# A change to a kernel

A Trainium2 kernel in raw Bass. Each change is traced through the code before it is run; then its result is given, and at the end why.

## The inputs

From the reference program:

~~~python
D_MODEL = 1024
BATCH = 1
SEQ = 512
DEPTH = 1
GRID_W = 64
CTX_LEN = 256
EPS = 1e-6
N_MOD = 6
SSD_EXPAND = 2
D_SSD = SSD_EXPAND * D_MODEL
SSD_HEADDIM = 64
SSD_HEADS = D_SSD // SSD_HEADDIM
SSD_GROUPS = 4
SSD_HPG = SSD_HEADS // SSD_GROUPS
SSD_STATE = 128
SSD_CONV = 3
SSD_CHUNK = 128
D_BC = SSD_GROUPS * SSD_STATE
D_XBC = D_SSD + 2 * D_BC
DT_MIN = 1e-3
DT_MAX = 1e-1
ATT_HEADS = 16
ATT_KV_HEADS = 4
ATT_GROUP = ATT_HEADS // ATT_KV_HEADS
ATT_HEADDIM = 64
WINDOW = 128
ATT_BLOCK = 128
D_Q = ATT_HEADS * ATT_HEADDIM
D_KV = ATT_KV_HEADS * ATT_HEADDIM
ROPE_BASE = 10000.0
D_FF = 2816
FFN_CONV = 3
N_BRANCH = 2
Z0 = 0
XBC0 = Z0 + D_SSD
DT0 = XBC0 + D_XBC
Q0 = DT0 + 2 * SSD_HEADS
K0 = Q0 + D_Q
V0 = K0 + D_KV
G0 = V0 + D_KV
D_IN = G0 + N_BRANCH * D_MODEL
CHUNK = 64
MEM_LEN = 256
NEG = -1e30
FOX_HEAD_DIM = 64
D_FOX = 3 * D_MODEL // 4
FOX_HEADS = D_FOX // FOX_HEAD_DIM
Q_BLOCK = 128
D_S5 = 3 * D_MODEL // 4
S5_GROUP = 16
S5_GROUPS = D_S5 // S5_GROUP
def setup_inputs(seed=0):
    out = dict(first_inputs(seed))
    for name, value in second_inputs(seed + 1).items():
        if name != "x":
            out[name + "_2"] = value
    return out
def setup_inputs(seed=0):
    import zlib
    import numpy as np
    out = dict(_drawn_inputs(seed))
    spreads = {}
    factors = {'ctx': 3.76,
     'b_mod': 5.101,
     'norm1_g': 4.253,
     'norm2_g': 3.496,
     'ssd_conv_b': 8.0,
     'ssd_d': 51.156,
     'ssd_norm_g': 6.457,
     'att_sink': 8.0,
     'ffn_conv_b': 8.0,
     'g_norm_2': 8.0,
     'g_mem_norm_2': 8.0,
     'g_final_2': 8.349,
     'b_merge_2': 41.701,
     'lam_re_2': 64.0,
     'lam_im_2': 64.0,
     'log_step_2': 62.712,
     's5_b_re_2': 64.0,
     's5_b_im_2': 64.0,
     's5_c_re_2': 64.0,
     's5_c_im_2': 64.0,
     'b_glu_2': 64.0}
    for name, (base, spread) in spreads.items():
        noise = np.random.default_rng([zlib.crc32(name.encode()), seed]).standard_normal(out[name].shape)
        drawn = base * np.exp(spread * noise) if base else spread * noise
        out[name] = __import__('jax').numpy.asarray(drawn.astype(out[name].dtype))
    for name, factor in factors.items():
        out[name] = (out[name] * factor).astype(out[name].dtype)
    return out
~~~

## The kernel

This version passes the check below. Parts that the changes do not touch are left out, as marked.

~~~python
from contextlib import ExitStack
import numpy as np
import concourse.bass as bass
from concourse import mybir
ALU = mybir.AluOpType
ACT = mybir.ActivationFunctionType
F32 = mybir.dt.float32
F32R = mybir.dt.float32r
BF16 = mybir.dt.bfloat16
AXX = mybir.AxisListType.X
P = 128
EPS = 1e-6
L = 512
# ... lines 14 to 36 left out
    def wait_ge(self, points):
        for name, v in points:
            if self.seen.get(name, 0) < v:
                self.seen[name] = v
                self.e.wait_ge(self.sems[name], v)
    def here(self):
        return [self.recent]
class Signal:
    def __init__(self, table, sems, sem, name, engine=None, by=1):
        sems[name] = sem
        self.table, self.sem, self.name, self.engine, self.by, self.n = table, sem, name, engine, by, 0
    def mark(self, *events):
        self.n += self.by
        if self.engine is not None:
            self.engine.recent = (self.name, self.n)
        for k in events:
            self.table.points.setdefault(k, []).append((self.name, self.n))
        return self.sem, self.by
    def so_far(self):
        return [(self.name, self.n)]
class Ring:
    def __init__(self, table, name, slots):
        self.table, self.name, self.slots, self.i = table, name, slots, 0
        self.users = [None] * len(slots)
    def take(self, use):
        k = self.i % len(self.slots)
        self.i += 1
        before, self.users[k] = self.users[k], use
        self.table.slots[self.name, use] = self.slots[k]
        return self.slots[k], before
# ... lines 67 to 73 left out
def merge(*tasks):
    whole = [sum(c for c, _ in t) for t in tasks]
    at, done, out = [0] * len(tasks), [0.0] * len(tasks), []
    while any(a < len(t) for a, t in zip(at, tasks)):
        _, i = min((done[i], i) for i, t in enumerate(tasks) if at[i] < len(t))
        cost, steps = tasks[i][at[i]]
        out += steps
        done[i] += cost / whole[i]
        at[i] += 1
    return out
CHUNKS = {0: [4, 5, 0, 1, 2], 1: [5, 4, 3, 2, 1]}
def ssd_steps(g):
    t = [(1.5, [("xt", g, 4), ("xt", g, 5)])]
    t.append((3.0, [("xt", g, c) for c in range(4)]))
    t.append((1.0, [("bt", g)]))
# ... lines 89 to 102 stand in the diff
            lead = []
        else:
            t.append((1.0, [("keep", g, c)]))
    return t
def xbc_steps(g):
    out, tail = [], []
    for i in range(6):
        out.append((8.5 if i < 5 else 5.5, tail + [("xbc", g, i)]))
        tail = [("conv", g, i)]
    return out + [(0.0, tail)]
# ... lines 113 to 129 left out
def window_steps():
    def shape(i):
# ... lines 132 to 189 left out
def powers_ops():
    ops = [("a", "first", 0)] + [("a", "double", k) for k in (1, 2, 4)] + [("a", "turn", 0)]
    ops += [("z8", "phase", i) for i in range(3)]
    for tab in ("z8", "q8"):
        ops.append((tab, "first", 0))
# ... lines 195 to 197 left out
N_POW = len(powers_ops())
def order():
    o = [("init",), ("norm1",)]
# ... lines 201 to 207 stand in the diff
    o += [("a2",)] + sum((s for _, s in z_steps(3)), []) + [("yrms",), ("fence", "ssd"), ("rope",)]
    o += [("q", 8), ("q", 9), ("kswap",)] + [("q", m) for m in range(8)]
    o += merge(window_steps(), gate_steps())
# ... lines 211 to 271 left out
    w, m, kt, _, _ = g
# ... lines 273 to 287 left out
        for _, _, split in self.blocks:
# ... lines 289 to 296 left out
def program(nc, A, out, plan, before):
    ctx = ExitStack()
    with ctx:
        table, sems = Table(), {}
        def signal(name, engine=None, by=1):
            return Signal(table, sems, ctx.enter_context(nc.semaphore(name)), name, engine, by)
        def at(*event):
            return before.points[event] if before else []
        def slot(ring, use):
            return before.slots[ring, use] if before else 0
        def take(engine, ring, use):
            k, user = ring.take(use)
            if user is not None:
                engine.wait_ge(at("free", ring.name, user))
            return k
        PE, ACTE, DVE, POOL, SP = (Engine(e, sems, n) for e, n in (
            (nc.tensor, "PE"), (nc.scalar, "ACT"), (nc.vector, "DVE"), (nc.gpsimd, "POOL"), (nc.sync, "SP")))
        FOUR = (PE, ACTE, DVE, POOL)
        gemm_done, mod_done, sums_done, turned = (signal(n, PE) for n in ("gemm_done", "mod_done", "sums_done", "turned"))
        ssd_done, scores_done, mixed, s5_done = (signal(n, PE) for n in ("ssd_done", "scores_done", "mixed", "s5_done"))
        w_high, x_high, a_moved, a_func, a_step = (signal(n, ACTE) for n in ("w_high", "x_high", "a_moved", "a_func", "a_step"))
# ... lines 318 to 324 stand in the diff
                                       "spill_out", "s5_in", "x_back", "o_out", "k_out", "k_in", "y5_in"))
        u_out = [signal(f"u_out{i}", by=16) for i in range(2)]
        y5_out = [signal(f"y5_out{i}", by=16) for i in range(2)]
        u_in = [signal(f"u_in{i}", by=16) for i in range(3)]
        def sbuf(name, shape, kb, dt=F32):
            return nc.alloc_sbuf_tensor_at(name, shape, dt, offset=384 + int(kb * 1024))
        cursor = [40 * 1024]
        def small(name, shape, dt=F32):
            n = int(np.prod(shape[1:])) * (2 if dt == BF16 else 4)
# ... lines 334 to 354 left out
        def C(name):
# ... lines 356 to 371 left out
        CTs = [sbuf(f"CTs{i}", [P, L], 117 + 13 * i) for i in (0, 1)]
        xsc_ = sbuf("xsc_", [P, 4, LC], 132)
        xtok = sbuf("xtok", [P, 6, 512], 136)
        Btok = sbuf("Btok", [P, 6, 128], 148)
# ... lines 376 to 387 stand in the diff
        csm, wdec, etot = sbuf("csm", [P, 6, 64], 219), sbuf("wdec", [P, 6, 64], 220.5), sbuf("etot", [P, 6, 64], 222)
        csd = A["csd"]
        kT = sbuf("kT", [P, 2, LT], 106)
# ... lines 391 to 475 left out
        def bank(use, ring, wide=1):
# ... lines 477 to 483 left out
            table.slots["bank", use] = b
            return b
        def bank_of(use):
            return slot("bank", use)
        def heads(x):
            return x.rearrange("p (r q) -> p r q", q=64)
# ... lines 490 to 495 stand in the diff
            n = i // 4
            lo, hi = max(n - 1, 0), min(n + 1, 3)
            nw = hi - lo + 1
            return n, i % 4, lo, hi, nw, 512 - nw * 128, nw * 128 + 256
        sq_ring = Ring(table, "sq", [0, 1])
        sq1_ring = Ring(table, "sq1", [0, 1])
        sqm_ring = Ring(table, "sqm", [0, 1])
# ... lines 503 to 512 left out
        def tensor_program():
# ... lines 514 to 576 left out
            for s in plan.order:
# ... lines 578 to 592 left out
                elif k == "dt":
# ... lines 594 to 601 left out
                    elif s[1] == 2:
                        b5, b6, b7 = (bank(("cum", i), (b,)) for i, b in enumerate((5, 6, 7)))
                        PE.wait_ge(at("log decay"))
                        e.matmul(wide6(b5)[:, :, 0:32], C("trif"), la[:, :, 0:32], start=True, stop=True)
                        e.matmul(wide6(b6)[:, :, 32:64], C("trib"), la[:, :, 32:64], start=True, stop=True)
                        e.matmul(wide6(b7), ones, la[:, :, :], start=True, stop=True).then_inc(*ssd_done.mark(("cumulated",)))
                    else:
                        b = bank("csturn", (3,))
                        PE.wait_ge(at("step weights"))
                        for c in range(4):
                            last = e.transpose(ps[0:64, b, c * 128:c * 128 + 128], csm[:, c, :], ident)
                        last.then_inc(*turned.mark(("sums turned",)))
# ... lines 614 to 637 left out
                elif k == "cb":
# ... lines 639 to 641 left out
                    for c in range(4):
                        t = slice(c * 128, (c + 1) * 128)
                        last = e.matmul(ps[:, b, t], BTs[g % 2][:, t], CTs[g % 2][:, t], start=True, stop=True)
                    last.then_inc(*ssd_done.mark(("cb", g)))
                elif k == "out":
                    _, g, c = s
                    b = bank(s, (5,))
                    PE.wait_ge(at("E", g, c))
                    for d in (0, 1):
                        PE.wait_ge(at("C scaled", g, c, d))
                        PE.wait_ge(at("entering", g, d, c))
# ... lines 653 to 661 stand in the diff
                elif k == "yrms":
                    rms("y")
                elif k == "rms":
# ... lines 665 to 682 left out
                elif k == "q":
# ... lines 684 to 689 left out
                    e.matmul(ps[:, b, :], C("perm"), x, start=True, stop=True).then_inc(*scores_done.mark(("permuted", m)))
# ... lines 691 to 815 left out
                elif k == "mpt":
# ... lines 817 to 821 left out
                    last.then_inc(*turned.mark(("mp turned", h, kb), *[("mP read", h)] * (kb == 1)))
# ... lines 823 to 835 left out
        def scalar_program():
# ... lines 837 to 847 left out
            def square(n, k, x, ring, buf, T):
                i = take(ACTE, ring, (n, k))
                e.activation(buf[:, i, 0:T], x, ACT.Square).then_inc(*a_func.mark(("square", n, k)))
            def root(n):
                _, r, tmp, T, _ = NORM[n]
                for t0 in range(0, T, L):
                    t1 = min(t0 + L, T)
                    ACTE.wait_ge(at("mean square", n, t0))
                    e.activation(tmp[:, 0, t0:t1], r[:, t0:t1], ACT.Sqrt).then_inc(*a_func.mark(("root", n, t0)))
            def high_part(x, k, src, *made):
                ACTE.wait_ge(list(made))
                dst = PAIR[x][0](k)
                e.copy(as_time(dst) if len(src.shape) == 3 else dst, src).then_inc(*x_high.mark(("high part", x, k)))
            def softplus(n, x, u, w, o):
                ACTE.wait_ge(at("abs", n))
                e.activation(u, u, ACT.Exp, scale=-1.0).then_inc(*a_func.mark(("exp abs", n)))
                ACTE.wait_ge(at("one plus", n))
# ... lines 865 to 876 stand in the diff
                last = e.activation(dst, S, ACT.Exp, bias=sm[:, 1:2], scale=scale, accum_out=sm[:, 2:3])
                if sink is None:
                    last.then_inc(*a_func.mark(event, drained))
                else:
                    last.then_inc(*a_func.mark(drained))
                    e.activation(sm[:, 3:4], sink, ACT.Exp, bias=sm[:, 1:2]).then_inc(*a_func.mark(event))
            for t, s in enumerate(plan.order):
                k = s[0]
                split_high(plan.upto[t])
                if k == "init":
                    ACTE.wait_ge(at("constants"))
                    e.activation(tmp16[:, :], V("c", 0, 16), ACT.Tanh, scale=0.5).then_inc(*a_func.mark(("tanh c",)))
# ... lines 889 to 897 left out
                elif k == "dt":
# ... lines 899 to 903 left out
                    elif s[1] == 1:
                        e.activation(rows[:, 64:128], rows[:, 64:128], ACT.Exp).then_inc(*a_func.mark(("a",)))
                        softplus("dt", flat(dt_), flat(csm), flat(wdec), flat(etot))
                    elif s[1] == 2:
                        ACTE.wait_ge(at("to end"))
                        e.activation(etot[:, :, :], wide6(bank_of(("cum", 2))), ACT.Exp).then_inc(
                            *a_func.mark(("chunk decay",), ("out of", ("cum", 2))))
                        ACTE.wait_ge(at("to end clamped"))
# ... lines 912 to 918 stand in the diff
                    m, cols = gemm_of(src)[1], gemm_of(src)[4]
                    for t0, t1 in cols:
                        key = (g, i, t0 > 0)
                        dst = (xsl[g % 2][:, i, :] if t0 == 0 else xsc_[:, i, :]) if i < 4 else BTs[g % 2][:, t0:t1] if i == 4 else CTs[g % 2][:, :]
                        ACTE.wait_ge(at("gemm", src, t0))
                        if g >= 2:
                            ACTE.wait_ge(at("group read", g - 2))
# ... lines 926 to 928 left out
                        taps(("x",) + key, ps[:, bank_of((src, t0)), 0:t1 - t0], t1 - t0, m, CW, dst)
                        j = take(ACTE, sq_ring, ("conv",) + key)
                        ACTE.wait_ge(at("taps", "x", *key))
# ... lines 932 to 940 stand in the diff
                            ACTE.wait_ge(at("y", g - 1, 3))
                        e.copy(xtok[:, c, :], ps[:, bank_of(s), :]).then_inc(*a_moved.mark(("x turned out", g, c), ("out of", s)))
                elif k == "bt":
                    g = s[1]
                    for c0, c1 in ((0, 4), (4, 6)):
                        ACTE.wait_ge(at("b turned", g, c0))
                        if g:
                            ACTE.wait_ge(at("y", g - 1, 3))
                        e.copy(Btok[:, c0:c1, :].rearrange("p a b -> p (a b)"), ps[:, bank_of(("bt", g, c0)), 0:(c1 - c0) * 128]).then_inc(
# ... lines 950 to 967 stand in the diff
                    i = take(ACTE, sq_ring, s)
                    ACTE.wait_ge(at("gemm", src, 0))
                    e.activation(sq[:, i, :], ps[:, bank_of((src, 0)), :], ACT.Tanh, scale=0.5).then_inc(*a_func.mark(("tanh z", m)))
                    ACTE.wait_ge(at("y gated", m))
                    e.activation(sq[:, i, :], yg[:, j, :], ACT.Square).then_inc(*a_func.mark(("y squared", m)))
                    e.activation(yg[:, j, :], yg[:, j, :], ACT.Copy, scale=V("sg", m)).then_inc(*a_step.mark())
                    ACTE.wait_ge(ACTE.here())
                    e.dma_start(A["ysc"][:, m, :], yg[:, j, :]).then_inc(*y_out.mark(("y stored", m)))
                elif k == "tmout":
                    _, name, q, c = s
                    if name == "w_v":
                        ACTE.wait_ge(at("group read", 2))
# ... lines 980 to 983 left out
                elif k == "kout":
                    m = s[1]
                    ACTE.wait_ge(at("group read", 2))
# ... lines 987 to 994 left out
                elif k == "fence":
# ... lines 996 to 1002 left out
                    if s[1] == "ssd":
                        ACTE.wait_ge(at("y stored", 15))
# ... lines 1005 to 1227 left out
        def vector_program():
# ... lines 1229 to 1240 left out
            def after_last():
                DVE.wait_ge(DVE.here())
# ... lines 1243 to 1393 left out
            for t, s in enumerate(plan.order):
                k = s[0]
                split_low(plan.upto[t])
                if k == "init":
                    DVE.wait_ge(at("constants"))
                    e.tensor_copy(maskb[:, 0, :], ident).then_inc(*v_made.mark())
                    e.tensor_copy(maskb[:, 1:3, :].rearrange("p a b -> p (a b)"), cst[:, 512:768]).then_inc(*v_made.mark(("bf16 masks",)))
# ... lines 1401 to 1404 left out
                    e.tensor_scalar(cs_[:, :], cs_[:, :], 0.5, None, ALU.mult).then_inc(*v_made.mark(("silu c",)))
# ... lines 1406 to 1409 left out
                elif k == "norm1":
# ... lines 1411 to 1414 left out
                    for j in range(8):
                        e.tensor_tensor(xin[:, j, :], xin[:, j, :], rstd1[:, :], ALU.mult).then_inc(*v_made.mark(("x normed", j)))
                elif k == "mod":
                    m = s[1]
                    DVE.wait_ge(at("modulation", m))
                    e.tensor_tensor(modS[:, m:m + 1, :], ps[:, bank_of(s), 0:2].rearrange("p (m s) -> p m s", s=2),
                                    V("bmod", m).unsqueeze(2).to_broadcast([P, 1, 2]), ALU.add).then_inc(
                        *v_moved.mark(("out of", s), ("mod", m)))
                elif k == "h1":
# ... lines 1424 to 1430 left out
                    e.tensor_scalar(v[:, 0:L], xin[:, j, 0:L], A1[:, j, 0:1], modS[:, j, 0:1], ALU.mult, ALU.add).then_inc(*v_made.mark())
# ... lines 1432 to 1434 left out
                elif k == "dt":
                    if s[1] == 1:
                        DVE.wait_ge(at("dt turned"))
                        e.tensor_tensor(dt_[:, :, :], wide6(bank_of("dtok")), rows[:, 0:64].unsqueeze(1).to_broadcast([P, 6, 64]), ALU.add).then_inc(
# ... lines 1439 to 1442 left out
                        e.scalar_tensor_tensor(out=la[:, :, :], in0=dt_[:, :, :], scalar=-1.0,
                                               in1=rows[:, 64:128].unsqueeze(1).to_broadcast([P, 6, 64]), op0=ALU.mult, op1=ALU.mult).then_inc(
                            *v_step.mark(("log decay",)))
                    elif s[1] == 2:
                        DVE.wait_ge(at("cumulated"))
                        for i, h in ((0, slice(0, 32)), (1, slice(32, 64))):
                            e.tensor_copy(csm[:, :, h], wide6(bank_of(("cum", i)))[:, :, h]).then_inc(*v_moved.mark(("out of", ("cum", i))))
                        after_last()
                        e.tensor_tensor(wdec[:, :, :], wide6(bank_of(("cum", 2))), csm[:, :, :], ALU.subtract).then_inc(*v_step.mark(("to end",)))
                        after_last()
                        e.tensor_scalar(flat(wdec), flat(wdec), 0.0, None, ALU.min).then_inc(*v_step.mark(("to end clamped",)))
                        DVE.wait_ge(at("decay to end"))
                        e.tensor_tensor(wdec[:, :, :], wdec[:, :, :], dt_[:, :, :], ALU.mult).then_inc(*v_step.mark(("step weights",)))
# ... lines 1456 to 1461 stand in the diff
                    m, cols = gemm_of(src)[1], gemm_of(src)[4]
                    for t0, t1 in cols:
                        key = (g, i, t0 > 0)
                        dst = (xsl[g % 2][:, i, :] if t0 == 0 else xsc_[:, i, :]) if i < 4 else BTs[g % 2][:, t0:t1] if i == 4 else CTs[g % 2][:, :]
                        taps(("x",) + key, ps[:, bank_of((src, t0)), 0:t1 - t0], t1 - t0, m, CW, dst, ("out of", (src, t0)))
                        th = sq[:, slot("sq", ("conv",) + key), 0:t1 - t0]
                        DVE.wait_ge(at("tanh", "x", *key))
                        e.scalar_tensor_tensor(out=dst, in0=th, scalar=1.0, in1=dst, op0=ALU.add, op1=ALU.mult).then_inc(
                            *v_made.mark(("x",) + key, ("free", "sq", ("conv",) + key)))
                elif k == "xt":
                    _, g, c = s
                    if c % 2:
# ... lines 1474 to 1476 left out
                        e.tensor_copy(xtok[:, c, :], ps[:, bank_of(s), :]).then_inc(*v_moved.mark(("x turned out", g, c), ("out of", s)))
                elif k == "state":
# ... lines 1479 to 1481 left out
                    if n == 0:
                        DVE.wait_ge(at("sums stored"))
                        DVE.wait_ge(at("state", g, d, n))
                        e.tensor_copy(dst, ps[:, bank_of(s), :]).then_inc(*v_moved.mark(("out of", s)))
                    else:
                        c, h0 = CHUNKS[d][n], d * 32 + g * 8
                        last = st0[:, :] if n == 1 else st[:, d, use - 1 if d == 0 else use + 1, :]
                        DVE.wait_ge(at("chunk decay"))
                        DVE.wait_ge(at("out of", ("state", g, d, n - 1)))
                        e.tensor_tensor(heads(stt_[:, :]), heads(last), head_scale(etot[:, c, h0:h0 + 8]), ALU.mult).then_inc(*v_step.mark())
# ... lines 1492 to 1495 left out
                        e.tensor_tensor(dst, stt_[:, :], ps[:, bank_of(s), :], ALU.add).then_inc(
                            *v_moved.mark(("entering", g, d, use), ("out of", s)))
                elif k == "cbm":
# ... lines 1499 to 1534 stand in the diff
                        DVE.wait_ge(at("y stored", 4 * g - 1))
                    DVE.wait_ge(at("y", g, c))
                    for j in range(4):
                        e.scalar_tensor_tensor(out=yg[:, j, c * 128:(c + 1) * 128], in0=xsl[g % 2][:, j, c * 128:(c + 1) * 128],
                                               scalar=V("dsk", 4 * g + j), in1=ps[:, bank_of(("out", g, c)), j * 128:(j + 1) * 128],
                                               op0=ALU.mult, op1=ALU.add).then_inc(
                            *v_moved.mark(*[("out of", ("out", g, c))] * (j == 3), *[("group read", g), ("y kept", g)] * (c == 3 and j == 3)))
                elif k == "zgate":
                    m = s[1]
                    src, j = ("z", m), m % 4
                    z = sq[:, slot("sq", s), :]
# ... lines 1546 to 1548 left out
                    e.tensor_tensor(yg[:, j, :], yg[:, j, :], z, ALU.mult).then_inc(*v_made.mark(("y gated", m)))
                    DVE.wait_ge(at("y squared", m))
                    if m == 0:
                        e.tensor_copy(acc[:, :], z).then_inc(*v_made.mark(("free", "sq", s), ("sum so far", "y", m)))
# ... lines 1553 to 1556 left out
                elif k == "a2":
                    DVE.wait_ge(at("mod", 47))
                    e.tensor_scalar(A2[:, :], modS[:, 32:40, 0], 1.0, None, ALU.add).then_inc(*v_made.mark())
                    after_last()
                    e.tensor_tensor(A2[:, :], A2[:, :], V("g2", 0, 8), ALU.mult).then_inc(*v_made.mark(("a2",)))
                elif k == "yrms":
                    rstd_of("y", 0.25 / 2048)
                    after_last()
                    e.tensor_scalar(rstd[:, :], rstd[:, :], 0.25, None, ALU.mult).then_inc(*v_made.mark())
# ... lines 1566 to 1576 left out
                elif k == "q":
# ... lines 1578 to 1588 left out
                    e.tensor_tensor(dst, dst, rt[:, i, :], ALU.add).then_inc(*v_made.mark(("rotated", m), ("free", "raw", m)))
# ... lines 1590 to 1850 left out
                    e.tensor_tensor(yf[:, m, :], x, yf[:, m, :], ALU.mult).then_inc(*v_made.mark(("free", "sq", src)))
# ... lines 1852 to 1867 left out
                    e.tensor_tensor(ym[:, h, :], x, ps[:, bank_of(s), :], ALU.mult).then_inc(*v_made.mark(("out of", s), ("free", "sq", src)))
# ... lines 1869 to 1898 left out
                elif k == "join":
# ... lines 1900 to 1902 left out
                    e.tensor_tensor(a, a, c, ALU.add).then_inc(*v_step.mark(("free", "gr", (2, m))))
                    if m >= 2:
                        DVE.wait_ge(at("free", "join", m - 2))
# ... lines 1906 to 1920 left out
        def pool_program():
# ... lines 1922 to 1924 left out
            def split_low(upto):
                while low[0] < min(upto, len(plan.blocks)):
# ... lines 1927 to 1931 left out
                    POOL.wait_ge(at("high", p))
                    e.tensor_tensor(wlo[:, i, 0:n], raww[:, p % RAWS, 0:n], whi[:, i, 0:n].bitcast(F32), ALU.subtract).then_inc(
                        *p_wlow.mark(("split", p), ("raw free", p)))
            def after_last():
                POOL.wait_ge(POOL.here())
            def low_part(x, k, src, *events):
                POOL.wait_ge(at("high part", x, k))
                l, h = PAIR[x][1](k), PAIR[x][0](k).bitcast(F32)
                if len(src.shape) == 3:
                    l, h = as_time(l), as_time(h)
                e.tensor_tensor(l, src, h, ALU.subtract).then_inc(*p_xlow.mark(("pair", x, k), *events))
            for t, s in enumerate(plan.order):
                k = s[0]
                split_low(plan.upto[t])
                if k == "state":
                    _, g, d, n = s
                    c, h0 = CHUNKS[d][n], d * 32 + g * 8
                    i = take(POOL, xw_ring, (g, d, n))
                    POOL.wait_ge(at("step weights"))
# ... lines 1951 to 1962 stand in the diff
                        POOL.wait_ge(at("x spilled"))
                        POOL.wait_ge(at("token major", "w_mv", 1, 1))
                        for j in range(8):
                            POOL.wait_ge(at("pair", "H", j))
                    else:
                        others(POOL, s[1])
# ... lines 1969 to 1978 left out
                elif k == "memh":
                    j = s[1]
                    POOL.wait_ge(at("pair", "pr", 21))
# ... lines 1982 to 1986 left out
                elif k == "s5tab":
# ... lines 1988 to 1993 left out
                    POOL.wait_ge(at("factor powers"))
                    POOL.wait_ge(at("B bar"))
                    if m:
                        POOL.wait_ge(at("B turned", m - 1, 1))
# ... lines 1998 to 2001 left out
                    e.tensor_tensor(o(0), o(0), tmp, ALU.subtract).then_inc(*p_step.mark(("B powers", m, 0)))
# ... lines 2003 to 2011 left out
                    POOL.wait_ge(at("phase powers"))
                    if m >= 2:
                        POOL.wait_ge(at("turns read", m - 2))
# ... lines 2015 to 2020 left out
                    e.tensor_tensor(r(0), r(0), tmp, ALU.subtract).then_inc(*p_step.mark())
# ... lines 2022 to 2026 left out
                    for q in (0, 1):
                        e.tensor_copy(magm[:, m % 2, q, :, 1:64], pk_[:, 4, n].unsqueeze(2).to_broadcast([P, 4, 63])).then_inc(
# ... lines 2029 to 2044 left out
        def sync_program():
# ... lines 2046 to 2055 left out
            def load_weights(upto):
                while loaded[0] < min(upto, len(plan.blocks)):
# ... lines 2058 to 2060 left out
                    if p >= RAWS:
                        SP.wait_ge(at("raw free", p - RAWS))
                    e.dma_start(raww[:, p % RAWS, 0:n], piece(key)).then_inc(*w_in[p % RAWS].mark(("landed", p)))
            for t, s in enumerate(plan.order):
                k = s[0]
                if k == "init":
                    e.dma_start(vc[:, :], A["vecs"]).then_inc(*const_in.mark())
                    e.dma_start(xin[:, :, 0:L], A["xT"]).then_inc(*x_in.mark())
# ... lines 2069 to 2074 stand in the diff
                elif k == "memload":
                    SP.wait_ge(at("product", 21))
                    e.dma_start(hm[:, :, :], A["memT"]).then_inc(*mem_in.mark(("memory in",)))
                elif k == "spill":
                    SP.wait_ge(at("x3", 7))
                    e.dma_start(A["xsc"], X[:, :, :]).then_inc(*spill_out.mark(("x spilled",)))
                elif k == "s5load":
                    others(SP, "two")
                    SP.wait_ge(at("x spilled"))
# ... lines 2084 to 2086 left out
                elif k == "u":
                    m = s[1]
                    SP.wait_ge(at("u", m))
                    e.dma_start(A["ud"][m].rearrange("g c t j -> (g c) (t j)"), uT[:, m % 2, :]).then_inc(*u_out[m % 2].mark(("u stored", m)))
                elif k == "s5u":
                    m = s[1]
                    SP.wait_ge(at("u stored", m))
                    if m >= 3:
                        SP.wait_ge(at("s5 out", m - 3))
                    for t in range(8):
                        e.dma_start(u8[16 * t:16 * t + 16, m % 3, :].rearrange("c (g j) -> c g j", j=64),
                                    A["ud"][m, :, :, t, :].rearrange("g c j -> c g j")).then_inc(*u_in[m % 3].mark(*[("u in chunks", m)] * (t == 7)))
                elif k == "s5k":
                    m = s[1]
                    SP.wait_ge(at("kernel out", m))
                    e.dma_start(A["kd"][m], Kt[:, m % 2, :]).then_inc(*k_out.mark(("kernel stored", m)))
                    SP.wait_ge(at("kernel stored", m))
                    if m:
                        SP.wait_ge(at("s5 out", m - 1))
                    else:
                        SP.wait_ge(at("no kernel"))
# ... lines 2108 to 2111 left out
                elif k == "s5gelu":
                    m = s[1]
                    SP.wait_ge(at("s5 y", m))
# ... lines 2115 to 2118 left out
                elif k == "yin":
                    for h in range(12):
                        SP.wait_ge(at("fattended", h))
                    SP.wait_ge(at("y5 stored", 4) + at("y5 stored", 5))
                    e.dma_start(ysv[:, :, :], A["yd"].rearrange("m g c t j -> (g c) m (t j)")).then_inc(*y5_in.mark(("y5 back",)))
                elif k == "xback":
                    others(SP, "glu")
                    SP.wait_ge(at("y5 gated", 5))
                    e.dma_start(X2[:, :, :], A["xsc"]).then_inc(*x_back.mark(("x back",)))
                elif k == "store":
                    j = s[1]
                    SP.wait_ge(at("result", j))
# ... lines 2131 to 2140 left out
def kernel(**inputs):
# ... lines 2142 to 2229 left out
        _np.ones((128, 128)), _np.cos(ang), sgn * _np.sin(ang)], axis=1).astype(f)
    def build(plan, before):
        nc = _bacc.Bacc("TRN2", target_bir_lowering=False, num_devices=1, dynamic_dma_scratch_size=256)
# ... lines 2233 to 2239 stand in the diff
        return nc, program(nc, A, out, plan, before)
    plan = Plan()
    _, table = build(plan, None)
    nc, _ = build(plan, table)
# ... lines 2244 to 2246 left out
~~~

## The check

Each version is built for the chip and then run in the instruction-level simulator with its race detector on. The run must end, and the outputs must be finite and agree with the reference within bounds. A version can fail by a data race, a semaphore race, a deadlock, NaN or inf, wrong values, a read of memory that it has not written, or a refusal by the build. The simulator fills memory that was never written with NaN and refuses most reads of bytes that still belong to an earlier tile.

## Change 1, to the kernel above

~~~diff
--- before.py
+++ after.py
@@ -89,14 +89,15 @@
     for d in (0, 1):
         t += [(2.2, [("state", g, d, n)]) for n in range(5)]
     def weights(c):
-        out = [[("cbm", g, c), ("decay", g, c, 0)], [("decay", g, c, 1)], [("scale", g, c, 0)], [("scale", g, c, 1)]]
+        out = [[("cap", g, c, 0), ("decay", g, c, 0), ("cap", g, c, 1), ("decay", g, c, 1)], [("cbm", g, c), ("cscale", g, c, 0), ("cscale", g, c, 1)],
+               [("scale", g, c, 0)], [("scale", g, c, 1)]]
         return [(2.0, s) for s in out]
     w = weights(0)
-    w[0][1].insert(0, ("cb", g))
+    w[1][1].insert(0, ("cb", g))
     t += w
     lead = [("both", g, 0)]
     for c in range(4):
-        t.append((6.5, lead + [("out", g, c)]))
+        t.append((6.5, lead + [("out", g, c), ("load", 4 * g + c + 2)]))
         if c < 3:
             t += weights(c + 1)
             t.append((1.0, [("both", g, c + 1), ("keep", g, c)]))
@@ -201,7 +202,7 @@
     for k in range(8):
         o += [("mod", k), ("mod", 8 + k), ("h1", k)]
     o += merge([(8.0, [("dt", i)]) for i in range(4)], xbc_steps(0))
-    o += merge(ssd_steps(0), xbc_steps(1))
+    o += [("load", 0), ("load", 1)] + merge(ssd_steps(0), xbc_steps(1))
     o += merge(ssd_steps(1), alternate(z_steps(0) + xbc_steps(2), mod_steps(range(16, 26))))
     o += merge(ssd_steps(2), alternate(z_steps(1) + xbc_steps(3), mod_steps(range(26, 36))))
     o += merge(ssd_steps(3), alternate(z_steps(2) + kv_steps(), mod_steps(range(36, 48))))
@@ -318,7 +319,7 @@
         v_wlow, v_xlow, v_moved, v_made, v_step = (signal(n, DVE) for n in ("v_wlow", "v_xlow", "v_moved", "v_made", "v_step"))
         p_wlow, p_xlow, p_made, p_step = (signal(n, POOL) for n in ("p_wlow", "p_xlow", "p_made", "p_step"))
         w_in = [signal(f"w_in{i}", by=16) for i in range(RAWS)]
-        bc_in = [signal(f"bc_in{i}", by=16) for i in range(3)]
+        bc_in = [signal(f"bc_in{i}", by=16) for i in range(4)]
         y_back = [signal(f"y_back{i}", by=16) for i in range(4)]
         const_in, x_in, cs_out, y_out, rope_in, swap_in, x_again, mem_in, spill_out, s5_in, x_back, o_out, k_out, k_in, y5_in = (
             signal(n, by=16) for n in ("const_in", "x_in", "cs_out", "y_out", "rope_in", "swap_in", "x_again", "mem_in",
@@ -376,12 +377,10 @@
         dtT = sbuf("dtT", [64, LT], 151)
         st = sbuf("st", [P, 2, 4, 512], 151)
         st0 = sbuf("st0", [P, 512], 167)
-        csT = sbuf("csT", [64, L], 167)
+        csT, ecsT = sbuf("csT", [64, L], 167), sbuf("ecsT", [64, L], 169)
         stt_ = sbuf("stt_", [P, 512], 169)
-        csbc = sbuf("csbc", [P, 3, 8, 128], 171)
-        cbm = sbuf("cbm", [P, 2, 128], 183)
-        Ew = sbuf("Ew", [P, 3, 8, 128], 184)
-        Cs = sbuf("Cs", [P, 2, 8, 128], 196)
+        ec = sbuf("ec", [P, 4, 2, 8, 128], 171)
+        cbm = sbuf("cbm", [P, 2, 128], 203)
         xw = sbuf("xw", [P, 2, 512], 204)
         yg = sbuf("yg", [P, 4, L], 208)
         dt_, la = sbuf("dt_", [P, 6, 64], 216), sbuf("la", [P, 6, 64], 217.5)
@@ -490,6 +489,8 @@
         def head_scale(x):
             return x.unsqueeze(2).to_broadcast([P, 8, 64])
         flat = lambda x: x.rearrange("p a b -> p (a b)")
+        inner = lambda g, c, d: ec[:, 2 * (c % 2) + d, 0, :, :]
+        outer = lambda g, c, d: ec[:, 2 * (c % 2) + d, 1, :, :]
         wide6 = lambda b: ps[:, b, 0:384].rearrange("p (c h) -> p c h", h=64)
         xcols = lambda g, j, c: xsl[g % 2][:, j, c * 128:(c + 1) * 128] if c < 4 else xsc_[:, j, (c - 4) * 128:(c - 3) * 128]
         def window(i):
@@ -653,9 +654,9 @@
                     for r in range(8):
                         o = ps[(r % 2) * 64:(r % 2) * 64 + 64, b, (r // 2) * 128:(r // 2 + 1) * 128]
                         h = slice(r * 64, r * 64 + 64)
-                        e.matmul(o, xtok[:, c, h], Ew[:, c % 2, r, :], start=True, stop=False)
-                        e.matmul(o, st[:, 0, c, h], Cs[:, 0, r, :], start=False, stop=False)
-                        last = e.matmul(o, st[:, 1, c, h], Cs[:, 1, r, :], start=False, stop=True)
+                        e.matmul(o, xtok[:, c, h], inner(g, c, 0)[:, r, :], start=True, stop=False)
+                        e.matmul(o, st[:, 0, c, h], outer(g, c, 0)[:, r, :], start=False, stop=False)
+                        last = e.matmul(o, st[:, 1, c, h], outer(g, c, 1)[:, r, :], start=False, stop=True)
                     last.then_inc(*ssd_done.mark(("y", g, c), *[("group read", g)] * (c == 3)))
                 elif k == "tm":
                     token_major(s)
@@ -865,12 +866,6 @@
                 e.activation(o, w, ACT.Ln).then_inc(*a_func.mark(("ln", n)))
             def taps(key, psum, T, m, names, dst):
                 e.activation(dst, psum, ACT.Identity, bias=V(names[3], m), scale=V(names[1], m)).then_inc(*a_func.mark(("middle tap",) + key))
-            def load_sums(g, c, d):
-                i = take(ACTE, bc_ring, (g, c, d))
-                ACTE.wait_ge(at("sums stored"))
-                e.dma_start(csbc[:, i, :, :], csd[d, g * 8:g * 8 + 8, c * 128:(c + 1) * 128].unsqueeze(0).to_broadcast([P, 8, 128])).then_inc(
-                    *bc_in[i].mark(("sums", g, c, d)))
-            bc_ring = Ring(table, "bc", [0, 1, 2])
             CW, FW = ("cw0", "cw1", "cw2", "cb"), ("fw0", "fw1", "fw2", "fb")
             def exp_row(dst, S, sm, scale, sink, event, ready, drained):
                 ACTE.wait_ge(ready)
@@ -912,7 +907,12 @@
                         e.activation(wdec[:, :, :], wdec[:, :, :], ACT.Exp).then_inc(*a_func.mark(("decay to end",)))
                     else:
                         ACTE.wait_ge(at("sums turned out"))
-                        e.dma_start(csd.rearrange("d h t -> (d h) t"), csT[:, :]).then_inc(*cs_out.mark(("sums stored",)))
+                        e.dma_start(csd[0].rearrange("d h t -> (d h) t"), csT[:, :]).then_inc(*cs_out.mark())
+                        e.activation(ecsT[:, :], csT[:, :], ACT.Exp).then_inc(*a_func.mark(("exp sums",)))
+                        ACTE.wait_ge(at("exp sums"))
+                        e.dma_start(csd[1].rearrange("d h t -> (d h) t"), ecsT[:, :]).then_inc(*cs_out.mark(("sums stored",)))
+                        ACTE.wait_ge(at("step clamped"))
+                        e.activation(la[:, 0:4, :], la[:, 0:4, :], ACT.Ln).then_inc(*a_func.mark(("log step",)))
                 elif k == "conv":
                     _, g, i = s
                     src = ("xbc", g, i)
@@ -932,9 +932,6 @@
                         e.activation(sq[:, j, 0:t1 - t0], dst, ACT.Tanh).then_inc(*a_func.mark(("tanh", "x") + key))
                 elif k == "xt":
                     _, g, c = s
-                    if c == 4:
-                        load_sums(g, 0, 0)
-                        load_sums(g, 0, 1)
                     if c % 2 == 0:
                         ACTE.wait_ge(at("x turned", g, c))
                         if g:
@@ -950,18 +947,13 @@
                             *a_moved.mark(("b rows", g), ("out of", ("bt", g, c0))))
                 elif k == "decay":
                     _, g, c, d = s
-                    i = slot("bc", (g, c, d))
-                    ACTE.wait_ge(at("sums", g, c, d))
-                    if c:
-                        ACTE.wait_ge(at("y", g, c - 1))
-                    elif g:
-                        ACTE.wait_ge(at("y", g - 1, 3))
-                    e.activation(Cs[:, d, :, :], csbc[:, i, :, :], ACT.Exp).then_inc(*a_func.mark(("exp sums", g, c, d), ("free", "bc", (g, c, d))))
-                    E = Ew[:, 2 if d else c % 2]
-                    ACTE.wait_ge(at("differences", g, c, d))
-                    e.activation(E, E, ACT.Exp).then_inc(*a_func.mark(("decays", g, c, d)))
-                    if c < 3:
-                        load_sums(g, c + 1, d)
+                    E = inner(g, c, d)
+                    ACTE.wait_ge(at("capped", g, c, d))
+                    ACTE.wait_ge(at("step in the exponent"))
+                    for r in range(8):
+                        h = d * 32 + g * 8 + r
+                        last = e.activation(E[:, r, :], E[:, r, :], ACT.Exp, bias=la[:, c, h:h + 1])
+                    last.then_inc(*a_func.mark(("decays", g, c, d)))
                 elif k == "zgate":
                     m = s[1]
                     src, j = ("z", m), m % 4
@@ -1456,6 +1448,9 @@
                     elif s[1] == 3:
                         DVE.wait_ge(at("sums turned"))
                         e.tensor_copy(csT[:, :], ps[0:64, bank_of("csturn"), :]).then_inc(*v_moved.mark(("sums turned out",), ("out of", "csturn")))
+                        e.tensor_scalar(la[:, 0:4, :], dt_[:, 0:4, :], 1e-30, None, ALU.max).then_inc(*v_step.mark(("step clamped",)))
+                        DVE.wait_ge(at("log step"))
+                        e.tensor_tensor(la[:, 0:4, :], la[:, 0:4, :], csm[:, 0:4, :], ALU.subtract).then_inc(*v_step.mark(("step in the exponent",)))
                 elif k == "conv":
                     _, g, i = s
                     src = ("xbc", g, i)
@@ -1499,36 +1494,35 @@
                     _, g, c = s
                     cb = ps[:, bank_of(("cb", g)), c * 128:(c + 1) * 128]
                     DVE.wait_ge(at("cb", g))
+                    if c:
+                        DVE.wait_ge(at("weighted", g, c - 1, 1))
+                    elif g:
+                        DVE.wait_ge(at("weighted", g - 1, 3, 1))
                     e.tensor_tensor(cbm[:, 0, :], cb, C("trif"), ALU.mult).then_inc(*v_moved.mark())
                     e.tensor_tensor(cbm[:, 1, :], cb, C("trib"), ALU.mult).then_inc(
                         *v_moved.mark(("masked", g, c), *[("out of", ("cb", g))] * (c == 3)))
-                elif k == "decay":
+                elif k == "cap":
                     _, g, c, d = s
-                    i, E = slot("bc", (g, c, d)), Ew[:, 2 if d else c % 2]
+                    h0 = d * 32 + g * 8
                     DVE.wait_ge(at("sums", g, c, d))
-                    if d == 0 and c >= 2:
-                        DVE.wait_ge(at("y", g, c - 2))
-                    elif d == 0 and g:
-                        DVE.wait_ge(at("y", g - 1, c + 2))
-                    elif d and (c or g):
-                        DVE.wait_ge(at("E", g, c - 1) if c else at("E", g - 1, 3))
-                    for r in range(8):
-                        h = d * 32 + g * 8 + r
-                        e.tensor_scalar(E[:, r, :], csbc[:, i, r, :], csm[:, c, h:h + 1], 0.0, ALU.subtract, ALU.min).then_inc(
-                            *v_step.mark(*[("differences", g, c, d), ("free", "bc", (g, c, d))] * (r == 7)))
+                    e.tensor_tensor(inner(g, c, d), inner(g, c, d), csm[:, c, h0:h0 + 8].unsqueeze(2).to_broadcast([P, 8, 128]), ALU.min).then_inc(
+                        *v_step.mark(("capped", g, c, d)))
+                elif k == "cscale":
+                    _, g, c, d = s
+                    DVE.wait_ge(at("x", g, 5, False))
+                    DVE.wait_ge(at("sums", g, c, d))
+                    e.tensor_tensor(outer(g, c, d), outer(g, c, d), CTs[g % 2][:, c * 128:(c + 1) * 128].unsqueeze(1).to_broadcast([P, 8, 128]),
+                                    ALU.mult).then_inc(*v_made.mark(("C scaled", g, c, d), *[("group read", g)] * (c == 3)))
                 elif k == "scale":
                     _, g, c, d = s
-                    E = Ew[:, 2 if d else c % 2]
                     DVE.wait_ge(at("decays", g, c, d))
                     DVE.wait_ge(at("masked", g, c))
-                    for r in range(8):
-                        h = d * 32 + g * 8 + r
-                        e.scalar_tensor_tensor(out=E[:, r, :], in0=E[:, r, :], scalar=dt_[:, c, h:h + 1], in1=cbm[:, d, :],
-                                               op0=ALU.mult, op1=ALU.mult).then_inc(*v_step.mark())
+                    e.tensor_tensor(inner(g, c, d), inner(g, c, d), cbm[:, d, :].unsqueeze(1).to_broadcast([P, 8, 128]), ALU.mult).then_inc(
+                        *v_step.mark(("weighted", g, c, d)))
                 elif k == "both":
                     _, g, c = s
-                    after_last()
-                    e.tensor_tensor(Ew[:, c % 2, :, :], Ew[:, c % 2, :, :], Ew[:, 2, :, :], ALU.add).then_inc(*v_made.mark(("E", g, c)))
+                    DVE.wait_ge(at("weighted", g, c, 0) + at("weighted", g, c, 1))
+                    e.tensor_tensor(inner(g, c, 0), inner(g, c, 0), inner(g, c, 1), ALU.add).then_inc(*v_made.mark(("E", g, c)))
                 elif k == "keep":
                     _, g, c = s
                     if g:
@@ -1951,12 +1945,6 @@
                     POOL.wait_ge(at("x turned out", g, c))
                     e.tensor_tensor(heads(xw[:, i, :]), heads(xtok[:, c, :]), head_scale(wdec[:, c, h0:h0 + 8]), ALU.mult).then_inc(
                         *p_made.mark(("xw", g, d, n)))
-                elif k == "decay":
-                    _, g, c, d = s
-                    POOL.wait_ge(at("x", g, 5, False))
-                    POOL.wait_ge(at("exp sums", g, c, d))
-                    e.tensor_tensor(Cs[:, d, :, :], Cs[:, d, :, :], CTs[g % 2][:, c * 128:(c + 1) * 128].unsqueeze(1).to_broadcast([P, 8, 128]),
-                                    ALU.mult).then_inc(*p_made.mark(("C scaled", g, c, d), *[("group read", g)] * (c == 3)))
                 elif k == "fence":
                     fence(POOL, s[1])
                     if s[1] == "two":
@@ -2069,6 +2057,17 @@
                     e.dma_start(xin[:, :, L:LT], A["ctxT"]).then_inc(*x_in.mark(("inputs",)))
                     e.dma_start(rows[:, :], A["rows"]).then_inc(*const_in.mark())
                     e.dma_start(cst[:, :], A["consts"][:, 0:896]).then_inc(*const_in.mark(("constants",)))
+                elif k == "load" and s[1] < 16:
+                    n = s[1]
+                    g, c = n // 4, n % 4
+                    SP.wait_ge(at("sums stored"))
+                    if n >= 2:
+                        SP.wait_ge(at("y", (n - 2) // 4, (n - 2) % 4))
+                    for d in (0, 1):
+                        i = 2 * (n % 2) + d
+                        for q in (0, 1):
+                            e.dma_start(ec[:, i, q, :, :], csd[q, d, g * 8:g * 8 + 8, c * 128:(c + 1) * 128].unsqueeze(0).to_broadcast([P, 8, 128])).then_inc(
+                                *bc_in[i].mark(*[("sums", g, c, d)] * q))
                 elif k == "reload":
                     others(SP, "att")
                     e.dma_start(X[:, :, :], A["xT"]).then_inc(*x_again.mark(("x again",)))
@@ -2233,7 +2232,7 @@
         A = {}
         for name, x in arr.items():
             A[name] = nc.dram_tensor(f"in_{name}", x.shape, _mybir.dt.float32, kind="ExternalInput").ap()
-        for name, shape in (("csd", (2, 32, 512)), ("xsc", (128, 8, 512)), ("ysc", (128, 16, 512)), ("ud", (6, 8, 16, 8, 64)),
+        for name, shape in (("csd", (2, 2, 32, 512)), ("xsc", (128, 8, 512)), ("ysc", (128, 16, 512)), ("ud", (6, 8, 16, 8, 64)),
                             ("yd", (6, 8, 16, 8, 64)), ("kd", (6, 128, 128))):
             A[name] = nc.dram_tensor(name, shape, _mybir.dt.float32, kind="Internal").ap()
         out = nc.dram_tensor("out_0", (128, 8, 512), _mybir.dt.float32, kind="ExternalOutput").ap()
~~~

### Trace

1. Hunks in order.
- `weights`: new steps `cap` and `cscale`; `cb` moves to the front of `w[1]`; `load` follows each `out`.
- `order`: `("load", 0), ("load", 1)` come before `ssd_steps(0)`.
- `bc_in`: 3 semaphores become 4.
- SBUF: `csbc`, `Ew`, `Cs` become `ec` at 171; `cbm` moves to 203; `ecsT` is at 169.
- Views `inner` and `outer`; PE `out` reads them.
- ACT: `load_sums` is removed; dt 3 stores two planes and takes a log; `decay` becomes eight biased exps.
- DVE: dt 3 builds `la`; new `cap` and `cscale`; `scale` becomes one `tensor_tensor`; `both` and `cbm` change their waits.
- POOL `decay` is removed; SP gains `load`; `csd` becomes (2,2,32,512).

2. Space. `ec` is 4·2·8·128·4 = 32768 B = 32 KiB, covering 171 to 203. `cbm` is 1 KiB, 203 to 204, and `xw` starts at 204. The old block (12 + 1 + 12 + 8 KiB) also covered 171 to 204. `ecsT` is 2 KiB, 169 to 171, and shares bytes with `stt_`, as `csT` does with `st0`. One more semaphore is small against the 256 on the core, of which some are reserved.

3. Can DVE overwrite `csT` or `ecsT` while the stores read them? Both DMAs use `cs_out`. The first `mark()` reaches 16, and the second, carrying "sums stored", reaches 32. With two DMAs sharing one semaphore, partial counts mix, as the Trainium skill's DMA page warns; here the only named value is the full 32, so both have landed. DVE state n = 0 waits for "sums stored" before `st0`, and `stt_` comes later. The exp that reads `csT` is awaited by `ACTE.wait_ge(at("exp sums"))` before the second store. Closed.

4. `la`. PE reads it for "cumulated", and DVE waits for that in dt 2, so the clamp in dt 3 overwrites dead data. The handoffs are "step clamped" to ACT Ln, "log step" to DVE subtract, and "step in the exponent" to the decay. `csm` was written in dt 2 and fenced by `after_last()`. No printed line reuses 217.5 to 219; the other allocations are left out.

5. Arithmetic. The old weight was dt·exp(min(cs_t − cs_s, 0)). The new one is exp(min(cs_t, cs_s) + ln dt − cs_s), the same value. The clamp at 1e-30 keeps Ln finite. The bias `la[:, c, h:h + 1]` is per partition s, and `cap` broadcasts `csm[:, c, h0:h0 + 8]` along t, so the axes agree. `C` is multiplied by exp(cs_t), now computed once in `ecsT`. For sums of a few hundred, the rounding is about 1e-5 to 1e-4. Closed.

6. Load shapes. `csd[0]` is (2,32,512), flattened to 64 rows like `csT`. The read `csd[q, d, g*8:g*8+8, c*128:...]` is [8,128], broadcast to [P,8,128], and `ec[:, i, q, :, :]` matches. For n = 0, i is 0 and 1; for n = 1, 2 and 3; for n = 2, 0 and 1 again; for n = 15, 2 and 3. The views use `2 * (c % 2) + d`, and n % 2 = c % 2 because 4g is even. The last `load` arguments, 16 and 17, are skipped by `s[1] < 16`.

7. Semaphore values. Each `bc_in[i]` gets two DMAs per load; "sums" is on q = 1, thus 32, 64, and so on to 256 over eight loads. Can a later load fill an earlier wait? Load n waits for y(n−2), whose E needed `cap(n−2, d)`, which had already waited for "sums" of that slot. No overlap.

8. Slot reuse. Load 2 overwrites slots 0 and 1 after y(0,0). Readers are PE, covered by y itself, and DVE `both`, which reads `inner(.,1)` and is covered through E. The `cscale` read of `outer` is covered through "C scaled". Load 5, g = 1, c = 1, waits for y(0,3): its slots 2 and 3 were last used by chunk 3. Closed. First loads 0 and 1 wait only for "sums stored". Previously 187 to 203 was first touched somewhat later, but also after those sums. They depend on the dt product, hence on the finished h1 work. Tenants in omitted lines cannot be checked beyond this.

9. DVE and ACT hazards. `cap` waits for "sums" at 32k, covering q = 0 and q = 1. The ACT decay waits for "capped". `scale` waits for "decays" and "masked". `both` waits for both "weighted" points. `cbm(c)` waits for `weighted(c-1, 1)`, a later count of the same `v_step` as d = 0, so both readers of `cbm` are done. For g > 0, c = 0 it uses `weighted(g-1, 3, 1)`. "C scaled" waits for x(g,5,False), and its "group read" point is now on `v_made`; ACT's conv g ≥ 2 still waits for every point of that event.

10. Only the eighth exp in `decay` increments. Is rows 0 to 6's completion carried? The loop writes disjoint `E[:, r, :]` slices, so there is no dependence inside it. The Trainium skill's PSUM page calls the ScalarE queue strict FIFO and says attached updates fire on completion. It does not say in so many words that ScalarE completions are ordered. Other printed ACT and DVE instructions almost all carry their own increment, so among them this is the place where a strict race detector could object. The FIFO statement makes ordered retirement the likely reading. It stays a residual risk.

11. Deadlock. For c = 0 the order is cap, decay, cap, decay, cb, cbm, cscale, cscale, scale, scale, both, out, load. Every wait in these steps names an earlier step, or an earlier action in the same step. `cap(0,2)` needs load 2, placed after out(0,0). `cap(1,0)` needs load 4, placed after out(0,2). Could SP, waiting for y, withhold weights PE needs for that y? Weights of steps up to `out` are bounded by `plan.upto`, which ACT and DVE also consume before each step. The SP call line is left out, but a call at each step that has weights issues them before the following `load`.

12. Legality and removals. The min and mult `tensor_tensor` operands are all in SBUF, full 128 partitions, with step-0 broadcasts only on inputs. ACT bias is [P,1] fp32. Removing POOL's branch leaves its "C scaled" event produced by DVE under the same key, and no printed line still names `Ew`, `Cs`, `csbc` or `bc_ring`.

13. Weighing. No certain fault was found. The riskiest new access is the SP write into a reused `ec` slot, closed by `SP.wait_ge(at("y", (n - 2) // 4, (n - 2) % 4))`. The remaining doubt is the seven exps without increments and the omitted lines. The forecast is a pass.

Verdict before the run: it passes the check (chance of passing: 76 in 100).

### Result

The version passed the check.

## Why change 1 passed

A near version produced NaN or inf:

~~~text
NonfiniteError: dt.float32@ec_90_set:[[8192, 128], [1, 128]]_acted has 2407 nonfinite elements, 14.691162109375%
~~~

From that version to this one:

~~~diff
--- before.py
+++ after.py
@@ -90,9 +90,9 @@
         t += [(2.2, [("state", g, d, n)]) for n in range(5)]
     def weights(c):
-        out = [[("cbm", g, c), ("decay", g, c, 0), ("cscale", g, c, 0)], [("decay", g, c, 1), ("cscale", g, c, 1)],
+        out = [[("cap", g, c, 0), ("decay", g, c, 0), ("cap", g, c, 1), ("decay", g, c, 1)], [("cbm", g, c), ("cscale", g, c, 0), ("cscale", g, c, 1)],
                [("scale", g, c, 0)], [("scale", g, c, 1)]]
         return [(2.0, s) for s in out]
     w = weights(0)
-    w[0][1].insert(0, ("cb", g))
+    w[1][1].insert(0, ("cb", g))
     t += w
     lead = [("both", g, 0)]
@@ -949,5 +949,5 @@
                     _, g, c, d = s
                     E = inner(g, c, d)
-                    ACTE.wait_ge(at("sums", g, c, d))
+                    ACTE.wait_ge(at("capped", g, c, d))
                     ACTE.wait_ge(at("step in the exponent"))
                     for r in range(8):
@@ -1502,4 +1502,10 @@
                     e.tensor_tensor(cbm[:, 1, :], cb, C("trib"), ALU.mult).then_inc(
                         *v_moved.mark(("masked", g, c), *[("out of", ("cb", g))] * (c == 3)))
+                elif k == "cap":
+                    _, g, c, d = s
+                    h0 = d * 32 + g * 8
+                    DVE.wait_ge(at("sums", g, c, d))
+                    e.tensor_tensor(inner(g, c, d), inner(g, c, d), csm[:, c, h0:h0 + 8].unsqueeze(2).to_broadcast([P, 8, 128]), ALU.min).then_inc(
+                        *v_step.mark(("capped", g, c, d)))
                 elif k == "cscale":
                     _, g, c, d = s
@@ -1512,6 +1518,6 @@
                     DVE.wait_ge(at("decays", g, c, d))
                     DVE.wait_ge(at("masked", g, c))
-                    e.scalar_tensor_tensor(out=inner(g, c, d), in0=inner(g, c, d), scalar=3e38, in1=cbm[:, d, :].unsqueeze(1).to_broadcast([P, 8, 128]),
-                                           op0=ALU.min, op1=ALU.mult).then_inc(*v_step.mark(("weighted", g, c, d)))
+                    e.tensor_tensor(inner(g, c, d), inner(g, c, d), cbm[:, d, :].unsqueeze(1).to_broadcast([P, 8, 128]), ALU.mult).then_inc(
+                        *v_step.mark(("weighted", g, c, d)))
                 elif k == "both":
                     _, g, c = s
~~~

The weak point is the biased exp in `decay`: `e.activation(E[:, r, :], E[:, r, :], ACT.Exp, bias=la[:, c, h:h + 1])`, computing exp(cs_t + ln dt − cs_s) before any mask. On the side that `cbm` later zeroes, cs_t − cs_s is positive and can be large, so fp32 exp overflows. The new `cap` step, `tensor_tensor(inner, inner, csm broadcast, ALU.min)`, replaces cs_t by min(cs_t, cs_s). The exponent is then at most ln dt, and kept entries are unchanged. `ACTE.wait_ge(at("capped", g, c, d))` puts it before the exp.

The near version had no `cap` step and waited for `sums` in place of `capped` there. Its message names `ec` and a 128 by 128 view with partition step 8192 = 4·2·8·128, which fits one `E[:, r, :]`: 2407 of 16384 is 14.69 %. In the printed code that exp is the only ScalarE instruction that writes `ec`, and the suffix `_acted` agrees with it. Its guard, `scalar=3e38` with `op0=ALU.min`, sat in `scale`, after the exp, too late for a check that rejects nonfinite values on the way. The deciding rule is that check: the section on the check lists NaN or inf as a failure, and the message shows it applied to an intermediate in `ec`; the overflow itself follows from the code. Whether the late clamp gives right values on a chip was not run.

The trace in hindsight. The forecast was right. Step 5 decided it: it wrote the weight as exp(min(cs_t, cs_s) + ln dt − cs_s) and matched it to the old form, but examined finiteness only for Ln and never asked what the exp does without the min. Step 13 accordingly ranked the `ec` slot reuse as riskiest instead of the exp. The pass settles step 10's doubt about seven exps without increments for this checker only. Step 4 (other allocations), step 8 (earlier tenants and the "somewhat later" first touch) and step 11 (the weight-loading call) rested in part on left-out lines or a guess.

To carry over. When a change folds a subtraction and a factor into an exp's bias ahead of a mask, bound the exponent on the entries the mask will zero, and check that the bound is applied before the exp, since a clamp after it leaves a nonfinite intermediate.
